# A change to a kernel

A Trainium2 kernel in raw Bass for eight cores. Each change is traced through the code before it is run; then its result is given, and at the end why.

## The inputs

From the reference program:

~~~python
D_MODEL = 1024
BATCH = 8
SEQ = 4096
DEPTH = 1
MEM_LEN = 256
MIX_WIDTH = D_MODEL
A_WIDTH = MIX_WIDTH // 2
B_WIDTH = MIX_WIDTH - A_WIDTH
A_HEADS = 4
A_HEAD_DIM = A_WIDTH // A_HEADS
B_HEADS = 4
CHUNK = 128
CONV_W = 3
IN_A = 2 * A_WIDTH
IN_B = 3 * B_WIDTH
IN_TOTAL = IN_A + IN_B
X_HEADS = 4
X_HEAD_DIM = D_MODEL // X_HEADS
D_FF = ((8 * D_MODEL // 3 + 255) // 256) * 256
EPS = 1e-6
kernel_name = "hybrid_sgu_shortconv_xattn_layer"
def setup_inputs(seed: int = 0) -> dict:
    key = jax.random.key(seed)
    ks = jax.random.split(key, 24)
    f32 = jnp.float32
    nrm = lambda k, shape, scale: jax.random.normal(k, shape, f32) * scale
    gain = lambda k, n: 1.0 + 0.02 * jax.random.normal(k, (n,), f32)
    return {
        "x": jax.random.normal(ks[0], (BATCH, SEQ, D_MODEL), f32),
        "mem": jax.random.normal(ks[1], (BATCH, MEM_LEN, D_MODEL), f32),
        "ln_mix_g": gain(ks[2], D_MODEL),
        "w_in": nrm(ks[3], (D_MODEL, IN_TOTAL), D_MODEL ** -0.5),
        "sgu_ln_g": gain(ks[4], A_WIDTH),
        "sgu_ln_b": nrm(ks[5], (A_WIDTH,), 0.02),
        "w_spatial": nrm(ks[6], (A_HEADS, CHUNK, CHUNK), CHUNK ** -0.5),
        "b_spatial": 1.0 + nrm(ks[7], (A_HEADS, CHUNK), 0.02),
        "conv_w": nrm(ks[8], (CONV_W, B_WIDTH), CONV_W ** -0.5),
        "grp_norm_a": gain(ks[9], A_WIDTH),
        "grp_norm_b": gain(ks[10], B_WIDTH),
        "w_out": nrm(ks[11], (MIX_WIDTH, D_MODEL), MIX_WIDTH ** -0.5),
        "ln_attn_g": gain(ks[12], D_MODEL),
        "ln_mem_g": gain(ks[13], D_MODEL),
        "w_q": nrm(ks[14], (D_MODEL, D_MODEL), D_MODEL ** -0.5),
        "w_kv": nrm(ks[15], (D_MODEL, 2 * D_MODEL), D_MODEL ** -0.5),
        "w_o": nrm(ks[16], (D_MODEL, D_MODEL), D_MODEL ** -0.5),
        "ln_ffn_g": gain(ks[17], D_MODEL),
        "w_gate_up": nrm(ks[18], (D_MODEL, 2 * D_FF), D_MODEL ** -0.5),
        "w_down": nrm(ks[19], (D_FF, D_MODEL), D_FF ** -0.5),
        "ln_final_g": gain(ks[20], D_MODEL),
    }
~~~

## The kernel

This version passes the check below. Parts that the changes do not touch are left out, as marked.

~~~python
import numpy as np
import concourse.bass as bass
import concourse.mybir as mybir
from concourse.bass_utils import run_bass_kernel_spmd
from itertools import count
F32 = mybir.dt.float32
BF16 = mybir.dt.bfloat16
U8 = mybir.dt.uint8
AF = mybir.ActivationFunctionType
ALU = mybir.AluOpType
AX = mybir.AxisListType
D = 1024
# ... lines 13 to 15 left out
MEM = 256
DFF = 2816
KF = DFF // 128
# ... lines 19 to 27 left out
    def wait_ge(self, sem, n):
        if n > self.seen.get(sem.name, 0):
            self.seen[sem.name] = n
            self.e.wait_ge(sem, n)
def build_program():
    nc = bass.Bass("TRN2", target_bir_lowering=False)
    x_d = nc.dram_tensor("x", [128, NS, 8, T], F32, kind="ExternalInput").ap()
    mem_d = nc.dram_tensor("mem", [128, 8, MEM], F32, kind="ExternalInput").ap()
# ... lines 36 to 41 left out
    w_o_d = nc.dram_tensor("w_o", [2, 128, 8, 512], F32, kind="ExternalInput").ap()
# ... lines 43 to 48 left out
    fold_d = nc.dram_tensor("fold", [4, 128, 8, 512], BF16, kind="Internal").ap()
# ... lines 50 to 75 left out
    o_h = alloc(KF * 1024)
# ... lines 77 to 82 left out
    def view(off, dt, *shape):
        n = 1
        for s_ in shape:
            n *= s_
        ap = big[:, off:off + n * (2 if dt == BF16 else 4)].bitcast(dt)
        if len(shape) == 2:
            ap = ap.rearrange("p (a b) -> p a b", a=shape[0])
        elif len(shape) == 3:
            ap = ap.rearrange("p (a b c) -> p a b c", a=shape[0], b=shape[1])
        return ap
# ... lines 93 to 114 left out
    xnA = view(o_xa, BF16, 8, 512)
    xnB = view(o_xb, BF16, 8, 512)
    hb = view(o_h, BF16, KF, 512)
    a = o_scr
    ynb = view(a, BF16, 8, 512)
    vnb = view(a + 8192, BF16, 4, 512)
    ybb = view(a + 12288, F32, 4, 512)
    ub = view(a + 20480, F32, 4, 512)
    vgb = view(a + 28672, F32, 4, 512)
    gcb = view(a + 28672, F32, 2, 512)
    tb = view(a + 32768, F32, 2, 512)
    zb = view(a + 36864, F32, 2, 514)
    pTb = view(a, BF16, 4, 1024)
    pTk = pTb.rearrange("p t (k c) -> p t k c", k=8)
    pb = view(a + 8192, F32, 2, 1024)
# ... lines 130 to 140 stand in the diff
    sq0 = view(a + 32768, BF16, 8, 512)
    hvg = [view(a + 8192 * b, F32, 4, 512) for b in range(2)]
    hub = [view(x2 + 8192 * b, F32, 4, 512) for b in range(2)]
    hyb = [view(a + 16384 + 8192 * b, F32, 4, 512) for b in range(2)]
    hvn = [view(a + 32768 + 4096 * b, BF16, 4, 512) for b in range(2)]
    hyn = [[hvn[b][:, c, :] for c in range(4)] +
           [view(x2 + 4096 * b + 1024 * c, BF16, 512) for c in range(4)] for b in range(2)]
    hp = view(a + 32768, F32, 2, 1024)
    hpn = [view(x2 + 8192 * b, BF16, 4, 1024) for b in range(2)]
# ... lines 150 to 156 stand in the diff
        return ps[:, b * 512:(b + 1) * 512]
    def pair(t):
        b = 4 + 2 * (t % 2)
        return ps[:, b * 512:(b + 2) * 512]
    def sems(names):
        return [nc.alloc_semaphore(n) for n in names.split()]
    (pe_v, pe_u, pe_gc, pe_val, pe_gb, pe_sp, pe_wout, pe_score, pe_tr, pe_vo, pe_gate, pe_up, pe_down, pe_sum,
     pe_E, pe_kv, pe_qk, pe_vof) = sems(
        "pe_v pe_u pe_gc pe_val pe_gb pe_sp pe_wout pe_score pe_tr pe_vo pe_gate pe_up pe_down pe_sum "
        "pe_E pe_kv pe_qk pe_vof")
    (act_sq0, act_r0, act_ln, act_rstd, act_ls, act_gv, act_gu, act_vn, act_gc, act_tap, act_psq, act_p0, act_qsq, act_q0, act_exp, act_tr, act_silu,
     act_kv, act_qk, act_vof, act_gx) = sems(
        "act_sq0 act_r0 act_ln act_rstd act_ls act_gv act_gu act_vn act_gc act_tap act_psq act_p0 act_qsq act_q0 act_exp act_tr act_silu "
        "act_kv act_qk act_vof act_gx")
    (dve_sq0, dve_sx, dve_sf, dve_so, dve_sa, dve_sb, dve_bn, dve_mv, dve_nm, dve_zp, dve_z, dve_t1,
     dve_t2, dve_gb, dve_sm, dve_ga, dve_rw, dve_gx, dve_mx, dve_nb, dve_rc, dve_pn, dve_rv, dve_mul, dve_rd,
     dve_padd, dve_qadd, dve_wt, dve_idb, dve_E, dve_mem, dve_vof) = sems(
        "dve_sq0 dve_sx dve_sf dve_so dve_sa dve_sb dve_bn dve_mv dve_nm dve_zp dve_z dve_t1 "
        "dve_t2 dve_gb dve_sm dve_ga dve_rw dve_gx dve_mx dve_nb dve_rc dve_pn dve_rv dve_mul dve_rd "
        "dve_padd dve_qadd dve_wt dve_idb dve_E dve_mem dve_vof")
# ... lines 177 to 185 left out
    out_fold = sems("out_fold0 out_fold1 out_fold2 out_fold3")
# ... lines 187 to 221 left out
        return 3 + 2 * i if i < NS - 2 else 2 * NS - 2 + (i - NS + 2)
    def p_head(cls, b, c):
        if cls in "ab":
            return 4 * c + 2 * b - 4 + (cls == "a")
        return {"t": 12, "f": 26}[cls] + 7 * b + c - 1
    def p_head_first(cls, b):
        return {"b": 1, "a": 2}[cls] + 2 * b if cls in "ab" else {"t": 5, "f": 7}[cls] + b
    def acc_head(cls, b):
        if b == 0:
            return acc[:, 0 if cls in "at" else 1, :]
        return acc[:, 0, :] if cls == "f" else sg[:, 0 if cls in "at" else 1, :]
    ACB_HEAD = {("a", 0): 0, ("b", 0): 1, ("a", 1): 2, ("b", 1): 3, ("t", 0): 0, ("t", 1): 2, ("f", 0): 1, ("f", 1): 0}
    def in_xn(m):
        return 16 * (m // 3 + (m % 3 == 2))
    def gu_bank(j, hf):
# ... lines 237 to 243 stand in the diff
        @block.tensor
        def _(e):
            pe = Waits(e)
            n_sum = [0]
            def product(out, ws, xk, done, first=None):
                nk = len(ws)
                for k in range(nk):
                    if first is not None:
                        first(k)
                    ins = e.matmul(out, lhsT=ws[k], rhs=xk[k], start=(k == 0), stop=(k == nk - 1))
                ins.then_inc(done, 1)
            def r1(n, k, *shape):
                g = g1(n, k)
                if k >= 8:
                    pe.wait_ge(in_fold[k - 8], 16 * (n - 1))
# ... lines 259 to 273 left out
            def v(n, j):
# ... lines 275 to 279 left out
                product(bank(4 + j), [xnA[:, k, j * 128:(j + 1) * 128] for k in range(8)],
                        [w[:, k, :] for k in range(8)], pe_v)
            def u(n, m):
                w = r1(n, 1, 8, 512)
                pe.wait_ge(act_gv, 4 * n + m + 1)
                product(bank(4 + m), [w[:, k, m * 128:(m + 1) * 128] for k in range(8)], xa, pe_u)
            def gc(n, m):
# ... lines 287 to 289 left out
                elif m == 1:
                    pe.wait_ge(dve_z, 4 * n + 1)
                elif m == 2:
# ... lines 293 to 295 left out
                product(bank((4, 5, 6, 5)[m]), [w[:, k, 0:128] for k in range(8)], xa, pe_gc)
            def val(n, m):
# ... lines 298 to 300 left out
                elif m == 1:
                    pe.wait_ge(dve_gb, 4 * n + 1)
                elif m == 2:
                    pe.wait_ge(dve_gb, 4 * n + 2)
                else:
                    pe.wait_ge(act_gc, 4 * n + 3)
                product(bank((5, 6, 7, 6)[m]), [w[:, k, 128:256] for k in range(8)], xa, pe_val)
            def gb(n, m):
# ... lines 309 to 311 left out
                elif m == 1:
                    pe.wait_ge(dve_sm, 4 * n + 1)
                elif m == 2:
# ... lines 315 to 317 left out
                product(bank((6, 7, 4, 7)[m]), [w[:, k, 256:384] for k in range(8)], xa, pe_gb)
            def sp(n, h):
# ... lines 320 to 322 left out
                elif h == 1:
                    pe.wait_ge(act_gc, 4 * n + 1)
                elif h == 2:
# ... lines 326 to 367 left out
            def wout(n, m):
# ... lines 369 to 371 left out
                elif m % 2:
# ... lines 373 to 378 left out
                mc = (m % 4) * 128
                product(bank(4 + m % 4), [w[:, k, mc:mc + 128] for k in range(8)], [ynb[:, k, :] for k in range(8)],
                        pe_wout, first)
            def score(n, t):
# ... lines 383 to 386 left out
                else:
                    pe.wait_ge(act_exp, 4 * n + t - 1)
# ... lines 389 to 393 left out
                ins.then_inc(pe_score, 1)
# ... lines 395 to 403 left out
            def vo(n, m):
                w = r1(n, 10 + m // 4, 8, 512)
                pe.wait_ge(act_tr, 4 * n + 4)
                if m < 4:
                    pe.wait_ge(act_exp, 4 * n + 4)
                else:
                    pe.wait_ge(dve_rv, 8 * n + m - 3)
                mc = (m % 4) * 128
                product(bank(4 + m % 4), [w[:, k, mc:mc + 128] for k in range(8)], [pTk[:, :, k, :] for k in range(8)],
                        pe_vo)
            def g(i, j):
# ... lines 415 to 419 left out
                for hf, done in ((0, pe_gate), (1, pe_up)):
                    at = 2 * j + hf
                    if j in (9, 10):
                        if i == 0:
                            pe.wait_ge(dve_rv, 16)
                        elif n < NS:
                            pe.wait_ge((dve_gb, act_gc, dve_z, dve_gb)[at - 18], 4 * n + (3 if at == 18 else 4))
                        else:
                            pe.wait_ge(dve_rv, 8 * n)
                    elif at < 3:
                        if i == 0:
                            pe.wait_ge(act_vof, 8)
                            pe.wait_ge(dve_vof, 8)
# ... lines 433 to 437 left out
                    product(bank(gu_bank(j, hf)), [w[:, hf, k, q:q + 128] for k in range(8)], xb, done, scaled)
            def d(i, m):
# ... lines 440 to 443 left out
                product(bank(d_bank(m)), [w[:, k, :] for k in range(KF)], [hb[:, k, :] for k in range(KF)], pe_down,
# ... lines 445 to 463 left out
            def hv(b, j):
                first = None
                if b == 0:
                    pe.wait_ge(dve_sx, 8 * min(j + 1, 3))
                    if j == 0:
                        def first(k):
                            if k == 0:
                                pe.wait_ge(in_wv, 16)
                            elif k == 4:
# ... lines 473 to 480 left out
                product(out, [xn[b][:, k, j * 128:(j + 1) * 128] for k in range(8)], [w[:, k, :] for k in range(8)],
                        pe_v, first)
            def hu(b, m):
# ... lines 484 to 489 left out
                else:
# ... lines 491 to 493 left out
                    else:
                        pe.wait_ge((act_gc, dve_z, dve_gb)[m], 1)
                    out = bank((5, 6, 7, 0)[m])
                product(out, [w[:, k, m * 128:(m + 1) * 128] for k in range(8)], xh[b], pe_u)
            def hgc_(k):
# ... lines 499 to 503 left out
                elif k == 1:
# ... lines 505 to 507 left out
                product(bank(4 if k else 5), [w[:, q, 0:128] for q in range(8)], xh[b], pe_gc)
            def hval(k):
# ... lines 510 to 513 left out
                elif k == 1:
# ... lines 515 to 517 left out
                product(bank(5 if k else 6), [w[:, q, 128:256] for q in range(8)], xh[b], pe_val)
            def hgb(k):
# ... lines 520 to 523 left out
                elif k == 1:
                    pe.wait_ge(act_gu, 6)
                else:
                    pe.wait_ge(dve_gb, k)
                product(bank(6 if k else 7), [w[:, q, 256:384] for q in range(8)], xh[b], pe_gb)
# ... lines 529 to 539 left out
            def hwout(b, m):
# ... lines 541 to 543 left out
                else:
                    pe.wait_ge((act_gc, dve_z, dve_gb, dve_sm)[m], 8)
# ... lines 546 to 550 left out
                mc = (m % 4) * 128
                product(bank(4 + m % 4), [w[:, k, mc:mc + 128] for k in range(8)], hyn[b], pe_wout, first)
            def hscore(b, t):
# ... lines 554 to 557 left out
                else:
                    pe.wait_ge(act_exp, 4 * b + t - 1)
                b2 = pair(t)
                for k in range(8):
                    for hf in range(2):
                        ins = e.matmul(b2[:, hf * 512:(hf + 1) * 512], lhsT=xn[b][:, k, t * 128:(t + 1) * 128],
                                       rhs=qkr[hf][:, k, :], start=(k == 0), stop=(k == 7))
                ins.then_inc(pe_score, 1)
            def htr(b, t):
                pe.wait_ge(dve_pn, 4 * b + t + 1)
                pe.wait_ge(act_tr, 4 * b + t)
                pe.wait_ge(act_ln, n_sum[0])
                pe.wait_ge(dve_idb, 1)
                b3 = bank(3).bitcast(BF16)
                for k in range(8):
# ... lines 573 to 584 stand in the diff
                product(bank(4 + m % 4), [vor[m // 4][:, k, mc:mc + 128] for k in range(8)],
                        [hpk[b][:, :, k, :] for k in range(8)], pe_vo)
            def kv(c):
                w = ring2((0, 1, 4, 5)[c // 4], 8, 512)
                pe.wait_ge(dve_mem, 8)
                if c < 3:
                    pe.wait_ge(act_gv if c else act_gu, 5 + c if c else 8)
                elif c == 8:
                    pe.wait_ge(act_qk, 16)
                elif c % 8 >= 3:
                    pe.wait_ge(act_kv, c - 2)
                mc = (c % 4) * 128
                product(bank(c % 8 % 3)[:, 0:MEM], [w[:, k, mc:mc + 128] for k in range(8)],
                        [memn[:, k, :] for k in range(8)], pe_kv)
            def qk(f):
                half, fc = divmod(f, 8)
                w = ring2(2 + half, 4, 1024)
                pe.wait_ge(act_kv, 8)
                pe.wait_ge(act_qk, f - 2)
                b = bank(f % 3)
                for hh in range(2):
                    for kk in range(2):
                        ins = e.matmul(b[:, hh * 256:(hh + 1) * 256],
                                       lhsT=w[:, hh * 2 + kk, fc * 128:(fc + 1) * 128],
                                       rhs=KVT[:, half * 4 + hh * 2 + kk, :], start=(kk == 0), stop=(kk == 1))
                ins.then_inc(pe_qk, 1)
            def vof(f):
# ... lines 612 to 623 stand in the diff
                for _ in range(n):
                    e.matmul(bank(0)[:, 0:128], lhsT=ones, rhs=ones, start=True, stop=True)
            def warm(out, freed, at, n):
                pe.wait_ge(freed, at)
                pe.wait_ge(dve_wt, 1)
                for _ in range(n):
                    e.matmul(out, lhsT=ones, rhs=wTm.rearrange("p a b -> p (a b)"), start=True, stop=True)
            def rw_sums():
                pe.wait_ge(dve_wt, 1)
                pe.wait_ge(act_ln, 1)
                for h in range(4):
                    ins = e.matmul(bank(3)[:, h * 128:(h + 1) * 128], lhsT=ones, rhs=wTm[:, h, :], start=True,
                                   stop=True)
                ins.then_inc(pe_E, 1)
            pe.wait_ge(pool_ones, 1)
# ... lines 639 to 656 left out
            for k in range(8):
                if k:
                    hgc_(k)
                    if k == 2:
# ... lines 661 to 663 left out
                        e.matmul(bank(3)[:, 0:MEM], lhsT=ones, rhs=acb[:, 2, 0:MEM], start=True,
# ... lines 665 to 669 left out
                if k == 3:
                    warm(bank(3), act_ln, n_sum[0], 6)
                if 3 <= k < 7:
                    kv(2 * k - 6)
                    kv(2 * k - 5)
            sum_head("a", 0, 10)
            for f in range(3):
                qk(f)
            warm(bank(4), act_gc, 8, 7)
            for f in range(3, 6):
                qk(f)
            sum_head("b", 0, 10)
            for f in range(6, 10):
                qk(f)
            sum_head("a", 1, 12)
            for f in range(10, 13):
                qk(f)
            sum_head("b", 1, 12)
            for f in range(13, 16):
                qk(f)
            for m in range(8):
# ... lines 691 to 732 stand in the diff
            sum_head("f", 0, 33)
            for m in range(1, 8):
                hvo(1, m)
            for i in range(NS):
                n = i + 1
                if i == 0:
                    for j in range(8):
                        g(0, j)
                    sum_head("f", 1, 40)
                    g(0, 8)
                    sum_x(2)
                    for j in range(9, 22):
                        g(0, j)
                    for m in range(8):
                        d(0, m)
# ... lines 748 to 770 left out
                sp(n, 0)
                sp(n, 1)
# ... lines 773 to 777 left out
                sp(n, 2)
                sp(n, 3)
# ... lines 780 to 832 left out
        def _(e):
# ... lines 834 to 875 left out
                    square(acc[:, 2, 0:cols], src, act_q0)
                else:
                    k += c - 1
                    act.wait_ge(dve_qadd, k - 1)
                    square(sqq[:, k % 2, 0:cols], src, act_qsq)
            def gv(n, j):
                act.wait_ge(pe_v, 4 * n + j + 1)
                act.wait_ge(dve_z if j < 2 else dve_ga, 4 * n)
                e.activation(out=vgb[:, j, :], in_=bank(4 + j), func=AF.Gelu_apprx_tanh).then_inc(act_gv, 1)
            def gu(n, m):
                act.wait_ge(pe_u, 4 * n + m + 1)
                act.wait_ge(dve_sa, 4 * n)
                act.wait_ge(pe_tr, 4 * n)
                e.activation(out=ub[:, m, :], in_=bank(4 + m), func=AF.Gelu_apprx_tanh).then_inc(act_gu, 1)
            def vn(n, j):
# ... lines 891 to 898 stand in the diff
            def gc(n, m):
                act.wait_ge(pe_gc, 4 * n + m + 1)
                act.wait_ge(dve_z, 4 * n + m - 1)
                if m == 0:
                    act.wait_ge(act_vn, 4 * n + 4)
                e.copy(out=gcb[:, m % 2, :], in_=bank((4, 5, 6, 5)[m])).then_inc(act_gc, 1)
            def tap0(n, m):
                act.wait_ge(dve_z, 4 * n + m + 1)
                act.wait_ge(dve_sb, 4 * n)
                e.activation(out=ybb[:, m, :], in_=zb[:, m % 2, 0:512], func=AF.Copy,
                             scale=cvec[:, C_CW + m:C_CW + m + 1]).then_inc(act_tap, 1)
            def sqb(n, m):
                act.wait_ge(dve_gb, 4 * n + m + 1)
                p_square("b", n, m, ybb[:, m, :])
            def sqa(n, h):
                act.wait_ge(dve_ga, 4 * n + h + 1)
# ... lines 915 to 931 left out
            def exps(n, t):
# ... lines 933 to 938 left out
                ins.then_inc(act_exp, 1)
            def trc(n, t):
                act.wait_ge(pe_tr, 4 * n + t + 1)
                act.wait_ge(pe_vo, 8 * n)
                e.copy(out=pTb[:, t, :], in_=bank(3).bitcast(BF16)).then_inc(act_tr, 1)
# ... lines 944 to 947 left out
            def p_square_head(cls, b, c, src):
                if c == 0:
                    if cls == "t":
                        act.wait_ge(dve_padd, 10 + 2 * b)
                    elif cls == "f":
# ... lines 953 to 970 left out
            def hgcopy(k):
                act.wait_ge(pe_gc, k + 1)
                act.wait_ge(dve_z, k - 1)
                e.copy(out=hgc[:, k % 2, :], in_=bank(4 if k else 5)).then_inc(act_gc, 1)
            def htap0(k):
                m, b = divmod(k, 2)
                act.wait_ge(dve_z, k + 1)
                e.activation(out=hyb[b][:, m, :], in_=hzb[:, k % 2, 0:512], func=AF.Copy,
                             scale=cvec[:, C_CW + m:C_CW + m + 1]).then_inc(act_tap, 1)
            def hsqb(k):
                m, b = divmod(k, 2)
                act.wait_ge(dve_gb, k + 1)
                p_square_head("b", b, m, hyb[b][:, m, :])
            def hsqa(k):
                m, b = divmod(k, 2)
                act.wait_ge(dve_ga, k + 1)
# ... lines 987 to 997 left out
            def hexps(b, t):
# ... lines 999 to 1003 left out
                                       in_=pair(t)[:, h * 256:(h + 1) * 256], func=AF.Exp, bias=nbs[:, s, h:h + 1],
                                       scale=rst[:, b, t:t + 1], accum_out=den[:, t % 2, h:h + 1])
                ins.then_inc(act_exp, 1)
            def htrc(b, t):
                act.wait_ge(pe_tr, 4 * b + t + 1)
                e.copy(out=hpT[b][:, t, :], in_=bank(3).bitcast(BF16)).then_inc(act_tr, 1)
            def kv(c):
                act.wait_ge(pe_kv, c + 1)
                if c == 8:
                    act.wait_ge(pe_qk, 16)
                e.mul(out=KVT[:, c % 8, :], in_=bank(c % 8 % 3)[:, 0:MEM],
                      mul=0.0625 if c < 8 else 1.0).then_inc(act_kv, 1)
            def qk(f):
                act.wait_ge(pe_qk, f + 1)
                act.wait_ge(act_vn, 8)
# ... lines 1019 to 1027 stand in the diff
            for j in range(4):
                hgv(0, j)
            for m in range(4):
                hgu(0, m)
                sqx_head(1, 2 * m)
            rstd(1, D)
            ln(0)
            hgcopy(0)
            htap0(0)
            for j in range(4):
                hvnorm(0, j)
            hsqb(0)
            for j in range(4):
                hgv(1, j)
            hgu(1, 0)
            act.wait_ge(in_mem, 16)
            q_square("mem", 0, 0, memT[:, 0, :], MEM)
            q_square("mem", 0, 1, memT[:, 1, :], MEM)
            for m in range(1, 4):
                hgu(1, m)
                q_square("mem", 0, 2 * m, memT[:, 2 * m, :], MEM)
                q_square("mem", 0, 2 * m + 1, memT[:, 2 * m + 1, :], MEM)
# ... lines 1050 to 1054 left out
            rstd(2, D, 0, MEM)
            hsqa(0)
            for k in range(2, 7):
# ... lines 1058 to 1061 left out
                if 4 <= k < 7:
                    kv(2 * k - 8)
                    kv(2 * k - 7)
            kv(6)
            kv(7)
# ... lines 1067 to 1075 left out
            for f in range(2, 6):
                qk(f)
            rstd(1, 512)
            for f in range(6, 10):
                qk(f)
            rstd(2, 512)
            for f in range(10, 13):
                qk(f)
            act.wait_ge(dve_sa, 4)
            rstd(0, 512)
            for f in range(13, 16):
                qk(f)
            for m in range(8):
                hsqt(0, m)
                hgx(0, m)
# ... lines 1091 to 1128 stand in the diff
            hsqf(1, 0)
            rstd(1, D)
            for m in range(1, 8):
                hsqf(1, m)
            for i in range(NS):
                n = i + 1
                if i == 0:
                    for j in range(8):
                        silu(0, j)
                        sqx(2, j)
                    act.wait_ge(dve_sf, 8)
                    rstd(1, D)
                    rstd(0, D)
                    silu(0, 8)
                    for j in range(9, 22):
                        silu(0, j)
# ... lines 1145 to 1236 left out
        def _(e):
# ... lines 1238 to 1241 left out
            def p_add(cls, n, c):
# ... lines 1243 to 1247 left out
                elif (cls, c) in (("a", 2), ("b", 2)):
# ... lines 1249 to 1268 left out
            def scale_f(n, k, c):
                if n == 0:
                    dve.wait_ge(pe_score, 8)
# ... lines 1272 to 1277 left out
            def scale_x(m, k, c):
                dve.wait_ge(pe_score, 4 * m)
# ... lines 1280 to 1290 left out
            def scales_a(n, k):
                dve.wait_ge(pe_vo, 8 * n)
                for c in range(4):
                    dve.wait_ge(dve_ga, 4 * n + c + 1)
                    scaled(ynb[:, c, :], ub[:, c, :], C_GA + c, 0, k, dve_sa)
            def scales_b(n, k):
                dve.wait_ge(pe_vo, 8 * n)
                for c in range(4):
                    dve.wait_ge(dve_gb, 4 * n + c + 1)
# ... lines 1300 to 1311 left out
            def z(n, m):
                zt = zb[:, m % 2, :]
                dve.wait_ge(act_tap, 4 * n + m - 1)
# ... lines 1315 to 1319 left out
            def taps(n, m):
# ... lines 1321 to 1326 left out
                dve.wait_ge(act_tap, k)
                for jj, done in ((1, dve_t1), (2, dve_t2)):
# ... lines 1329 to 1333 left out
            def gb(n, m):
                dve.wait_ge(pe_gb, 4 * n + m + 1)
                dve.wait_ge(dve_t2, 4 * n + m + 1)
                tt(ybb[:, m, :], bank((6, 7, 4, 7)[m]), ybb[:, m, :], ALU.mult, dve_gb)
            def spg(n, h):
                k = 4 * n + h + 1
                dve.wait_ge(pe_sp, k)
                dve.wait_ge(dve_ga, k - 2)
# ... lines 1342 to 1349 left out
                tt(ub[:, h, :], t, ub[:, h, :], ALU.mult, dve_ga)
# ... lines 1351 to 1359 left out
            def mx(n, t):
                k = 4 * n + t + 1
                dve.wait_ge(pe_score, k)
# ... lines 1363 to 1368 left out
            def pn(n, t):
                k = 4 * n + t + 1
                q = 4 * (n % 2) + t
                src = (hp if n < 2 else pb)[:, t % 2, :]
                dst = (hpn[n] if n < 2 else pnb)[:, t, :]
                dve.wait_ge(act_exp, k)
                e.reciprocal(out=rdn[:, q, :], in_=den[:, t % 2, :]).then_inc(dve_rc, 1)
                dve.wait_ge(dve_rc, k)
                e.tensor_tensor(out=dst.rearrange("p (h m) -> p h m", h=4), in0=src.rearrange("p (h m) -> p h m", h=4),
                                in1=rdn[:, q, :].unsqueeze(2).to_broadcast([128, 4, 256]),
                                op=ALU.mult).then_inc(dve_pn, 1)
            def rv(n, m):
                dve.wait_ge(pe_vo, 8 * n + m + 1)
                xm = xs[:, n % 3, m, :]
                tt(xm, bank(4 + m % 4), xm, ALU.add, dve_rv)
            def mul(i, j):
# ... lines 1385 to 1390 stand in the diff
                xm = xs[:, i % 3, m, :]
                tt(xm, bank(d_bank(m)), xm, ALU.add, dve_rd)
            def p_add_head(cls, b, c):
                k = p_head(cls, b, c)
                dve.wait_ge(act_psq, k + 1)
                if c == 1:
                    dve.wait_ge(act_p0, p_head_first(cls, b))
                else:
                    dve.wait_ge(dve_padd, p_head(cls, b, c - 1) + 1)
                src = acc_head(cls, b)
                last = 3 if cls in "ab" else 7
                tt(acb[:, ACB_HEAD[cls, b], :] if c == last else src, src, sqp[:, k % 2, :], ALU.add, dve_padd)
            def sqx_head(b):
                for c in range(1, 8, 2):
                    dve.wait_ge(in_xq[b][c // 2], 16)
# ... lines 1406 to 1417 left out
            def hz(k):
                m, b = divmod(k, 2)
                zt = hzb[:, k % 2, :]
                dve.wait_ge(act_tap, k - 1)
                if b:
                    dve.wait_ge(dve_zp, 2 * k)
                elif k == 0:
# ... lines 1425 to 1428 left out
                tt(zt[:, 2:514], bank(5 if k else 6), hgc[:, k % 2, :], ALU.mult, dve_z)
            def htaps(k):
                m, b = divmod(k, 2)
                zt = hzb[:, k % 2, :]
# ... lines 1433 to 1436 left out
                dve.wait_ge(act_tap, k + 1)
                for jj, done in ((1, dve_t1), (2, dve_t2)):
# ... lines 1439 to 1443 left out
            def hgb(k):
                m, b = divmod(k, 2)
                dve.wait_ge(pe_gb, k + 1)
                dve.wait_ge(dve_t2, k + 1)
                tt(hyb[b][:, m, :], bank(6 if k else 7), hyb[b][:, m, :], ALU.mult, dve_gb)
            def hspg(k):
                h, b = divmod(k, 2)
                dve.wait_ge(pe_sp, k + 1)
                dve.wait_ge(dve_ga, k - 1)
                dve.wait_ge(dve_E, 4)
                t = htb[:, k % 2, :]
# ... lines 1455 to 1458 left out
                dve.wait_ge(dve_sm, k + 1)
                dve.wait_ge(act_gu, 4 * b + h + 1)
                tt(hub[b][:, h, :], t, hub[b][:, h, :], ALU.mult, dve_ga)
            def hscales_a(b, k):
                s = 0 if b == 0 else 2
                dve.wait_ge(pe_sp, 7 + b)
                for c in range(4):
                    scaled(hyn[b][c], hub[b][:, c, :], C_GA + c, s, k, dve_sa)
            def hscales_b(b, c, k):
                s = 1 if b == 0 else 0
                dve.wait_ge(dve_sa, 4)
                scaled(hyn[b][4 + c], hyb[b][:, c, :], C_GB + c, s, k, dve_sb)
            def hrw(b, m):
                dve.wait_ge(pe_wout, 8 * b + m + 1)
                xm = xs[:, b, m, :]
# ... lines 1474 to 1482 stand in the diff
            dve.wait_ge(pool_id, 1)
            e.tensor_copy(out=idb, in_=ident).then_inc(dve_idb, 1)
            dve.wait_ge(pool_wt, 4)
            e.tensor_copy(out=wTm, in_=wTf).then_inc(dve_wt, 1)
            for j in range(4):
                st(0, j)
            dve.wait_ge(pe_E, 1)
            dve.wait_ge(in_bsp, 16)
            for h in range(4):
                e.scalar_tensor_tensor(out=E[:, h, :], in0=bank(3)[:, h * 128:(h + 1) * 128],
                                       scalar=cvec[:, C_BLN + h:C_BLN + h + 1], in1=bspb[:, h, :], op0=ALU.mult,
                                       op1=ALU.add).then_inc(dve_E, 1)
            sqx_head(1)
            scales_x_head(1, rstd())
            ln(0)
# ... lines 1498 to 1502 left out
            for c in range(1, 8):
                q_add("mem", 0, c, MEM)
            ln(1)
            k_mem = rstd()
            for k in range(8):
# ... lines 1508 to 1518 left out
                if k == 2:
                    for c in range(8):
                        scaled(memn[:, c, :], memT[:, c, :], C_MEM + c, 2, k_mem, dve_mem, MEM)
# ... lines 1522 to 1526 left out
                hscales_b(0, c, k)
            hscales_a(1, rstd())
            k = rstd()
            for m in range(8):
                hrw(0, m)
                if m < 4:
                    hscales_b(1, m, k)
                if m > 1:
                    p_add_head("t", 0, m - 1)
            for m in range(8):
                hrw(1, m)
                if m == 0:
                    p_add_head("t", 0, 7)
                elif m > 1:
                    p_add_head("t", 1, m - 1)
            p_add_head("t", 1, 7)
# ... lines 1543 to 1567 stand in the diff
                    p_add_head("f", 0, m - 1)
            p_add_head("f", 0, 7)
            rv(1, 0)
            k = rstd()
            rv(1, 1)
            for m in range(2, 8):
                if m < 4:
                    scale_f(0, k, 2 * m - 4)
                    scale_f(0, k, 2 * m - 3)
                else:
                    scale_f(0, k, m)
                rv(1, m)
                p_add_head("f", 1, m - 1)
            p_add_head("f", 1, 7)
            for i in range(NS):
                n = i + 1
# ... lines 1584 to 1726 left out
        def _(e):
# ... lines 1728 to 1730 left out
            def load2(i, k):
                q = g2(i, k)
                if k < 11:
                    e.dma_start(out=slot2(q, 2, 8, 256), in_=w_gu_d[k]).then_inc(in_r2[q % 3], 16)
                else:
                    e.dma_start(out=slot2(q, KF, 128), in_=w_dn_d[k - 11]).then_inc(in_r2[q % 3], 16)
# ... lines 1737 to 1747 left out
            def once(g, src, *shape):
                e.dma_start(out=slot2(g, *shape), in_=src).then_inc(in_r2[g % 3], 16)
# ... lines 1750 to 1766 left out
            once(0, w_k_d[0], 8, 512)
            pool.wait_ge(pe_v, 8)
            load_cv(0, 1)
            once(1, w_k_d[1], 8, 512)
            pool.wait_ge(pe_u, 8)
            load_cv(0, 2)
            pool.wait_ge(dve_mem, 8)
            once(2, w_qT_d[0], 4, 1024)
            pool.wait_ge(pe_gb, 2)
            load_cv(0, 3)
            pool.wait_ge(pe_kv, 4)
            once(3, w_qT_d[1], 4, 1024)
            pool.wait_ge(pe_gb, 4)
            load_wo(0, 0)
            pool.wait_ge(pe_gb, 6)
            load_wo(0, 1)
            pool.wait_ge(pe_kv, 8)
            once(4, w_v_d[0], 8, 512)
            pool.wait_ge(pe_qk, 8)
# ... lines 1786 to 1801 stand in the diff
            load2(0, 2)
            for k in range(6, 9):
                pool.wait_ge(pe_up, 2 * k - 10)
                load2(0, k)
            pool.wait_ge(pe_up, 8)
            load_vu(2, 0)
            pool.wait_ge(pe_up, 10)
            load_vu(2, 1)
            pool.wait_ge(pe_up, 12)
            load_cv(2, 0)
            for k in range(9, 14):
                pool.wait_ge(pe_up, 2 * k - 4)
                load2(0, k)
            for k in range(14, 19):
                pool.wait_ge(pe_down, k - 13)
                load2(0, k)
            for k in range(3):
                pool.wait_ge(pe_down, 6 + k)
                load2(1, k)
            for i in range(1, NS):
                n = i + 1
                mix = n < NS
                if not mix:
                    for k in range(6, 19):
# ... lines 1826 to 1831 left out
                        else:
                            load2(i, k)
# ... lines 1834 to 1840 left out
                load2(i, 3)
# ... lines 1842 to 1845 left out
                load2(i, 4)
# ... lines 1847 to 1850 left out
                load2(i, 5)
# ... lines 1852 to 1854 left out
                for k in range(6, 14):
                    pool.wait_ge(pe_up, 22 * i + 2 * k - 4)
                    load2(i, k)
                for k in range(14, 17):
                    pool.wait_ge(pe_down, 8 * i + k - 13)
                    load2(i, k)
                pool.wait_ge(pe_score, 4 * n + 4)
# ... lines 1862 to 1865 left out
                for k in range(17, 19):
                    pool.wait_ge(pe_down, 8 * i + k - 13)
                    load2(i, k)
                pool.wait_ge(pe_vo, 8 * n + 4)
                if n + 1 < NS:
                    load_vu(n + 1, 1)
                    pool.wait_ge(pe_down, 8 * i + 6)
                    load2(i + 1, 0)
                    pool.wait_ge(pe_vo, 8 * n + 8)
                    load_cv(n + 1, 0)
                    for k in range(1, 3):
                        pool.wait_ge(pe_down, 8 * i + 6 + k)
                        load2(i + 1, k)
                else:
# ... lines 1880 to 1882 left out
                    for k in range(3, 6):
                        pool.wait_ge(pe_down, 8 * i + 3 + k)
                        load2(n, k)
        @block.sync
        def _(e):
            sp = Waits(e)
            def x_load(m):
                e.dma_start(out=xs[:, m % 3], in_=x_d[:, m]).then_inc(in_x[m % 3], 16)
            def fold_load(n, k):
                q = g1(n, 8 + k)
                sp.wait_ge(out_fold[k], 16)
                e.dma_start(out=slot1(q, 8, 512), in_=fold_d[k]).then_inc(in_fold[k], 16)
            e.dma_start(out=cvec, in_=cvec_d).then_inc(in_cvec, 16)
            for b in range(2):
                for q in range(4):
                    e.dma_start(out=xs[:, b, 2 * q:2 * q + 2, :],
                                in_=x_d[:, b, 2 * q:2 * q + 2, :]).then_inc(in_xq[b][q], 16)
                if b == 0:
                    e.dma_start(out=wTf, in_=wspT_d).then_inc(in_wsp, 16)
                    e.dma_start(out=bspb, in_=bspb_d).then_inc(in_bsp, 16)
                    sp.wait_ge(in_wv, 16)
            e.dma_start(out=memT, in_=mem_d).then_inc(in_mem, 16)
            sp.wait_ge(act_qk, 8)
# ... lines 1906 to 1917 stand in the diff
                e.dma_start(out=y_d[:, i - 1], in_=xs[:, (i - 1) % 3]).then_inc(out_y[(i - 1) % 3], 16)
                if n == NS:
                    break
                sp.wait_ge(pe_gb, 4 * n + 4)
                fold_load(n, 0)
                sp.wait_ge(pe_wout, 8 * n + 4)
                fold_load(n, 1)
                if i + 2 < NS:
                    sp.wait_ge(out_y[(i - 1) % 3], 16 * ((i - 1) // 3 + 1))
                    x_load(i + 2)
                sp.wait_ge(pe_wout, 8 * n + 8)
                fold_load(n, 2)
                sp.wait_ge(pe_score, 4 * n + 4)
                fold_load(n, 3)
            for c in range(4):
                sp.wait_ge(dve_so, 8 * NS - 6 + 2 * c)
                e.dma_start(out=y_d[:, NS - 1, 2 * c:2 * c + 2, :],
                            in_=xs[:, (NS - 1) % 3, 2 * c:2 * c + 2, :]).then_inc(out_yl[c], 16)
            for b in range(3):
                sp.wait_ge(out_y[b], 16 * len(range(b, NS - 1, 3)))
            for c in range(4):
                sp.wait_ge(out_yl[c], 16)
    return nc
def _host_layout(inputs):
# ... lines 1942 to 1972 left out
    for b in range(8):
        d = dict(shared)
        d["x"] = f(x[b].reshape(NS, T, 8, 128).transpose(3, 0, 2, 1))
        d["mem"] = f(mem[b].reshape(MEM, 8, 128).transpose(2, 1, 0))
# ... lines 1977 to 1985 left out
~~~

## The check

Each version is built for the chip and then run in the instruction-level simulator with its race detector on. The run must end, and the outputs must be finite and agree with the reference within bounds. A version can fail by a data race, a semaphore race, a deadlock, NaN or inf, wrong values, a read of memory that it has not written, or a refusal by the build. The simulator fills memory that was never written with NaN and refuses most reads of bytes that still belong to an earlier tile.

## Change 1, to the kernel above

~~~diff
--- before.py
+++ after.py
@@ -130,11 +130,11 @@
     pnb = view(a + 16384, BF16, 4, 1024)
     x2 = o_x + 2 * 16384
     memT = view(o_r2 + 2 * SLOT, F32, 8, MEM)
-    memn = view(o_h, BF16, 8, MEM)
-    KVT = view(o_h + 4096, BF16, 8, MEM)
-    hgc = view(o_h + 8192, F32, 2, 512)
-    htb = view(o_h + 12288, F32, 2, 512)
-    hzb = view(o_h + 16384, F32, 2, 514)
+    hgc = view(o_h, F32, 2, 512)
+    htb = view(o_h + 4096, F32, 2, 512)
+    hzb = view(o_h + 8192, F32, 2, 514)
+    memn = view(o_h + 14336, BF16, 8, MEM)
+    KVT = view(o_h + 18432, BF16, 8, MEM)
     ident = view(a + 24576, F32, 128)
     wTf = view(a + 25088, F32, 4, 128)
     bspb = view(a + 27136, F32, 4, 128)
@@ -150,7 +150,7 @@
     hpT = [view(a + 16384 + 8192 * b, BF16, 4, 1024) for b in range(2)]
     hpk = [t.rearrange("p t (k c) -> p t k c", k=8) for t in hpT]
     qkr = [view(a + k * 8192, BF16, 8, 512) for k in range(2)]
-    vor = qkr
+    vor = [view(o_h + k * 8192, BF16, 8, 512) for k in range(2)]
     xn = [xnA, xnB]
     ps = nc.alloc_psum_tensor("ps", [128, 4096], F32)
     def bank(b):
@@ -237,7 +237,6 @@
         if j in (9, 10):
             return 4 + 2 * (j - 9) + hf
         return (2 * j + hf - (4 if j > 10 else 0)) % 3
-    VOF_BANK = (0, 1, 2, 4, 5)
     def d_bank(m):
         return (40 + m) % 3
     with nc.Block() as block:
@@ -573,12 +572,11 @@
                     ins = e.transpose(b3[:, k * 128:(k + 1) * 128], hpn[b][:, t, k * 128:(k + 1) * 128], idb)
                 ins.then_inc(pe_tr, 1)
             def hvo(b, m):
-                pe.wait_ge(act_vof, 8)
-                pe.wait_ge(dve_vof, 8)
+                pe.wait_ge(act_vof, 4 * (m // 4) + 4)
+                pe.wait_ge(dve_vof, 4 * (m // 4) + 4)
                 pe.wait_ge(act_tr, 4 * b + 4)
                 if b == 0 and m < 4:
-                    pe.wait_ge(act_exp, 8)
-                    pe.wait_ge(dve_vof, 8)
+                    pe.wait_ge(act_exp, 7 + m // 2)
                 else:
                     pe.wait_ge(dve_rv, 8 * b + m - 3)
                 mc = (m % 4) * 128
@@ -612,12 +610,10 @@
                 half, hm = divmod(f, 8)
                 h, mc = hm // 2, hm % 2
                 w = ring2(6 + half, 8, 512)
-                pe.wait_ge(act_kv, 16)
-                if f >= 5:
-                    pe.wait_ge(act_vof if f % 2 else dve_vof, (f - 5) // 2 + 1)
-                elif f >= 3:
-                    pe.wait_ge(act_exp, 7)
-                product(bank(VOF_BANK[f % 5]), [KVT[:, h * 2 + kk, mc * 128:(mc + 1) * 128] for kk in range(2)],
+                pe.wait_ge(act_kv, 12 + 4 * half)
+                if f >= 3:
+                    pe.wait_ge(dve_vof if f % 2 == 0 else act_vof, (f - 3) // 2 + 1)
+                product(bank(f % 3), [KVT[:, h * 2 + kk, mc * 128:(mc + 1) * 128] for kk in range(2)],
                         [w[:, h * 2 + kk, :] for kk in range(2)], pe_vof)
             def warm_first(n):
                 pe.wait_ge(pool_ones, 1)
@@ -691,42 +687,50 @@
                 hwout(0, m)
             for m in range(4):
                 hwout(1, m)
+                kv(8 + m)
             pe.wait_ge(dve_padd, 19)
             sum_tokens(ACB_HEAD["t", 0])
             for m in range(4, 8):
                 hwout(1, m)
-            kv(8)
+                kv(8 + m)
             hscore(0, 0)
-            kv(9)
+            vof(0)
             hscore(0, 1)
-            kv(10)
+            vof(1)
             pe.wait_ge(dve_padd, 26)
             sum_tokens(ACB_HEAD["t", 1])
             hscore(0, 2)
             htr(0, 0)
-            kv(11)
+            vof(2)
+            vof(3)
             hscore(0, 3)
             htr(0, 1)
-            kv(12)
+            vof(4)
+            vof(5)
             hscore(1, 0)
             htr(0, 2)
-            kv(13)
+            vof(6)
+            vof(7)
             hscore(1, 1)
             htr(0, 3)
-            kv(14)
+            vof(8)
+            vof(9)
             hscore(1, 2)
             htr(1, 0)
-            kv(15)
+            vof(10)
+            vof(11)
             hscore(1, 3)
             htr(1, 1)
-            for f in range(8):
-                vof(f)
+            vof(12)
+            vof(13)
+            hvo(0, 0)
             htr(1, 2)
-            for f in range(8, 16):
-                vof(f)
+            hvo(0, 1)
+            vof(14)
+            vof(15)
+            hvo(0, 2)
             htr(1, 3)
-            warm(bank(6), act_exp, 8, 6)
-            for m in range(8):
+            for m in range(3, 8):
                 hvo(0, m)
             hvo(1, 0)
             pe.wait_ge(act_tr, 8)
@@ -891,8 +895,8 @@
                 act.wait_ge(dve_nm, n + 1)
                 act.wait_ge(pe_sp, 4 * n)
                 if n == 2:
-                    act.wait_ge(out_fold[2], 16)
-                    act.wait_ge(out_fold[3], 16)
+                    act.wait_ge(out_fold[0], 16)
+                    act.wait_ge(out_fold[1], 16)
                 act.wait_ge(dve_pn, 4 * n)
                 e.activation(out=vnb[:, j, :], in_=vgb[:, j, :], func=AF.Identity,
                              bias=nmr[:, n % 2, j:j + 1], scale=sdv[:, n % 2, j:j + 1]).then_inc(act_vn, 1)
@@ -1019,9 +1023,11 @@
                 e.copy(out=qkr[f // 8][:, f % 8, :], in_=bank(f % 3)).then_inc(act_qk, 1)
             def vof(f):
                 act.wait_ge(pe_vof, f + 1)
-                act.wait_ge(pe_score, 8)
-                act.wait_ge(out_fold[f // 8], 16)
-                e.copy(out=vor[f // 8][:, f % 8, :], in_=bank(VOF_BANK[f % 5])).then_inc(act_vof, 1)
+                act.wait_ge(dve_t2, 8)
+                act.wait_ge(dve_ga, 8)
+                if f >= 14:
+                    act.wait_ge(pe_kv, 16)
+                e.copy(out=vor[f // 8][:, f % 8, :], in_=bank(f % 3)).then_inc(act_vof, 1)
             for c in range(0, 8, 2):
                 sqx_head(0, c)
             rstd_first()
@@ -1091,38 +1097,36 @@
             for m in range(4):
                 hsqt(1, m)
                 hgx(1, m)
+                kv(8 + m)
             rstd(0, D, 0, 4, rst[:, 0, :])
             for m in range(4, 8):
                 hsqt(1, m)
                 hgx(1, m)
-            kv(8)
-            kv(9)
+                kv(8 + m)
             hexps(0, 0)
-            kv(10)
+            vof(0)
             hexps(0, 1)
             rstd(0, D, 0, 4, rst[:, 1, :])
             hexps(0, 2)
             htrc(0, 0)
-            kv(11)
+            vof(2)
             hexps(0, 3)
             htrc(0, 1)
-            kv(12)
+            vof(4)
             hexps(1, 0)
             htrc(0, 2)
-            kv(13)
+            vof(6)
             hexps(1, 1)
             htrc(0, 3)
-            kv(14)
+            vof(8)
             hexps(1, 2)
             htrc(1, 0)
-            kv(15)
+            vof(10)
+            htrc(1, 1)
             hexps(1, 3)
-            htrc(1, 1)
-            for f in range(0, 8, 2):
-                vof(f)
+            vof(12)
             htrc(1, 2)
-            for f in range(8, 16, 2):
-                vof(f)
+            vof(14)
             htrc(1, 3)
             for m in range(8):
                 hsqf(0, m)
@@ -1385,6 +1389,9 @@
                 dve.wait_ge(pe_up, 22 * i + j + 1)
                 dve.wait_ge(act_silu, 22 * i + j + 1)
                 dve.wait_ge(pe_down, 8 * i)
+                if i == 0 and j == 0:
+                    dve.wait_ge(out_fold[2], 16)
+                    dve.wait_ge(out_fold[3], 16)
                 tt(hb[:, j, :], bank(gu_bank(j, 1)), sg[:, j % 2, :], ALU.mult, dve_mul)
             def rd(i, m):
                 dve.wait_ge(pe_down, 8 * i + m + 1)
@@ -1474,9 +1481,12 @@
                 tt(xm, bank(4 + m % 4), xm, ALU.add, dve_rw)
             def vof(f):
                 dve.wait_ge(pe_vof, f + 1)
-                dve.wait_ge(pe_score, 8)
-                dve.wait_ge(out_fold[f // 8], 16)
-                e.tensor_copy(out=vor[f // 8][:, f % 8, :], in_=bank(VOF_BANK[f % 5])).then_inc(dve_vof, 1)
+                dve.wait_ge(dve_gb, 8)
+                dve.wait_ge(dve_ga, 8)
+                dve.wait_ge(act_tap, 8)
+                if f >= 14:
+                    dve.wait_ge(pe_kv, 16)
+                e.tensor_copy(out=vor[f // 8][:, f % 8, :], in_=bank(f % 3)).then_inc(dve_vof, 1)
             dve.wait_ge(in_cvec, 16)
             sqx_head(0)
             scales_x_head(0, rstd())
@@ -1543,25 +1553,29 @@
             rt()
             mx(0, 0)
             mx(0, 1)
+            vof(1)
             pn(0, 0)
             mx(0, 2)
+            vof(3)
             pn(0, 1)
             mx(0, 3)
+            vof(5)
             pn(0, 2)
             rt()
             mx(1, 0)
+            vof(7)
             pn(0, 3)
             mx(1, 1)
+            vof(9)
             pn(1, 0)
             mx(1, 2)
+            vof(11)
             pn(1, 1)
             mx(1, 3)
+            vof(13)
             pn(1, 2)
-            for f in range(1, 8, 2):
-                vof(f)
             pn(1, 3)
-            for f in range(9, 16, 2):
-                vof(f)
+            vof(15)
             for m in range(8):
                 rv(0, m)
                 if m > 1:
@@ -1786,16 +1800,16 @@
             once(5, w_v_d[1], 8, 512)
             pool.wait_ge(pe_qk, 16)
             once(6, w_o_d[0], 8, 512)
+            pool.wait_ge(pe_kv, 12)
+            once(7, w_o_d[1], 8, 512)
+            pool.wait_ge(pe_kv, 16)
+            load2(0, 0)
             pool.wait_ge(pe_gb, 8)
             lend(0, 3)
             pool.wait_ge(pe_wout, 12)
             lend(0, 4)
             pool.wait_ge(pe_wout, 16)
             lend(0, 5)
-            pool.wait_ge(pe_kv, 12)
-            once(7, w_o_d[1], 8, 512)
-            pool.wait_ge(pe_kv, 16)
-            load2(0, 0)
             pool.wait_ge(pe_vof, 8)
             load2(0, 1)
             pool.wait_ge(pe_vof, 16)
@@ -1906,12 +1920,14 @@
             e.dma_start(out=fold_d[0], in_=qkr[0]).then_inc(out_fold[0], 16)
             sp.wait_ge(act_qk, 16)
             e.dma_start(out=fold_d[1], in_=qkr[1]).then_inc(out_fold[1], 16)
+            sp.wait_ge(act_vof, 4)
+            sp.wait_ge(dve_vof, 4)
+            e.dma_start(out=fold_d[2], in_=vor[0]).then_inc(out_fold[2], 16)
+            sp.wait_ge(act_vof, 8)
+            sp.wait_ge(dve_vof, 8)
+            e.dma_start(out=fold_d[3], in_=vor[1]).then_inc(out_fold[3], 16)
             sp.wait_ge(pe_tr, 8)
             x_load(2)
-            for k in range(2):
-                sp.wait_ge(act_vof, 4 * k + 4)
-                sp.wait_ge(dve_vof, 4 * k + 4)
-                e.dma_start(out=fold_d[2 + k], in_=vor[k]).then_inc(out_fold[2 + k], 16)
             for i in range(1, NS):
                 n = i + 1
                 sp.wait_ge(dve_so, 8 * i)
~~~

### Trace

1. The hunks, in order.
- Views: hgc, htb, hzb move to o_h+0, +4096, +8192; memn to +14336, KVT to +18432.
- `vor` moves from `qkr` to o_h and o_h+8192.
- VOF_BANK goes; PE `vof` uses bank f%3 with new waits on act_kv, act_vof and dve_vof.
- PE `hvo` has smaller waits on act_vof, dve_vof and act_exp.
- PE order: kv(8..15) goes between the hwout(1,m), and vof between the hscore and htr calls; warm(bank 6) is gone.
- ACT `vn` at n == 2 waits for out_fold 0 and 1 instead of 2 and 3. ACT `vof` has new waits, and the ACT order changes.
- DVE `mul` waits for out_fold 2 and 3; DVE `vof` has new waits and order.
- Pool: once(7) and load2(0,0) move ahead of the lends.
- Sync: fold_d 2 and 3 are stored before x_load(2).

2. Layout. o_h holds 22*1024 = 22528 bytes. hgc 0–4096, htb 4096–8192, hzb 8192 + 2*514*4 = 12304, memn 14336–18432, KVT 18432–22528. Everything fits, with no overlap among these five.

3. Does vor overwrite live data? vor[0] covers hgc and htb. vor[1] covers 8192–16384, so hzb and the first four memn chunks.
- The memn overlap begins at 14336 = 8192 + 6*1024, which is f = 14, and both engines have `if f >= 14: wait_ge(pe_kv, 16)`.
- hgc and hzb: ACT waits dve_t2 8, and the taps wait act_tap, which follows dve_z. DVE waits dve_gb 8 (after dve_t2 8) and act_tap 8.
- htb: both wait dve_ga 8.

The overlaps are covered.

4. Do hb writes meet vor? `mul(0,0)` waits out_fold[2] and [3], which finish the DMA reads. The PE reads of vor in hvo precede the g products, and MATMULs complete in program order (the Trainium skill, TensorE page), so pe_up implies them. At n == 2 vnb (a+8192) lies in qkr[1]; ACT waits out_fold 0 and 1, the stores that read qkr. The write to ynb follows through dve_ga and the spatial products. Closed.

5. Ring2 slots: once(7) takes slot 1, last used by once(4) for kv 8..11, released by pe_kv 12. load2(0,0) comes next, after pe_kv 16, which releases once(5). The lends now come later, and their text is left out, but kv's weights are queued before them, so the kv products do not wait on a lend.

6. The kv banks, c%8%3: kv(8) 0, kv(9) 1, kv(10) 2, kv(11) 0, kv(12) 1, kv(13) 2, kv(14) 0, kv(15) 1. `pe.wait_ge(act_kv, c - 2)` for c = 11 is 9, so kv(8) is evacuated; for c = 15 it is 13, so kv(12) is evacuated. After PE issues kv(15), PE therefore knows act_kv >= 13 and no more.

7. Then vof. Its first wait is `pe.wait_ge(act_kv, 12 + 4 * half)`, 12 for f = 0..7, already satisfied; for f < 3 there is no other wait apart from the weights.
- vof(0) writes bank 0, last written by kv(14). ACT's `e.mul(out=KVT[:, 6, :], in_=bank(0)...)` makes act_kv 15.
- vof(1) writes bank 1, last written by kv(15), whose read makes act_kv 16.
- vof(2) writes bank 2, last written by kv(13), whose read makes act_kv 14.

Each needed count exceeds 13. Question: does anything between supply it?

8. Between kv(15) and vof(0) there is only hscore(0,0). Its body writes pair(0), banks 4 and 5, and its first-tile waits are left out (lines 554 to 557). The data it needs are xn[0], qkr and banks 4 and 5. xn[0] was finished by hgx(0,·), before any kv(8+m) on ACT. The banks are released by DVE hrw(1,4) and hrw(1,5). DVE's hrw(1,5) sits after p_add_head("t",1,3), tied to ACT hsqt(1,3), which precedes kv(11). None of these dependencies reaches ACT's kv(14).

9. vof(1) follows hscore(0,1), which needs banks 6 and 7, released by hrw(1,7). That comes after p_add_head("t",1,5), tied to hsqt(1,5), before kv(13). ACT kv(15) comes after hgx(1,7), later still. dve_padd 26 is awaited only before sum_tokens("t",1), after vof(1). That wait covers vof(2), since hsqt(1,7) follows kv(13) and kv(14) on ACT's FIFO, but not the first two.

10. The operands: half selects the w_o half, while h = hm//2 runs 0..3 within each half, so f = 4..7 read KVT[4..7], which need act_kv 13 to 16. The wait of 12 does not match. vof(3) waits act_vof 1, and ACT's vof(0) is queued behind kv(15); with ScalarE strict FIFO, f >= 3 sits behind those writes. f = 0..2 read KVT 0..3, complete at 12. So the operand side is ordered through vof(0), and the bank side for f = 0 and 1 stays open.

11. Banks for f >= 3: vof(3) bank 0, after ACT vof(0): act_vof 1. vof(4) bank 1, after DVE vof(1): dve_vof 1. vof(14) bank 2, after DVE vof(11): dve_vof 6. vof(15) bank 0, after ACT vof(12): act_vof 7. All match.

12. Deadlock? ACT hexps(1,3) sits behind htrc(1,1), which needs PE htr(1,1), which needs pn(1,1), behind DVE vof(11); PE issues vof(11) earlier. PE vof(13) needs act_vof 6, ACT vof(10), queued before htrc(1,1). htr(1,2) needs pn(1,2), behind DVE vof(13), issued earlier on PE. No cycle appears.

13. hvo: m = 0, 1 use banks 4 and 5, last held by score(1,2): act_exp 7. m = 2, 3 use 6 and 7: act_exp 8. vor halves: counts 4 and 8 match the even and odd split. The sync stores use the same counts.

14. Forecast: the first fault is PE vof(0) overwriting PSUM bank 0 (and vof(1) bank 1) with no visible order against ACT's reads of kv(14) and kv(15). The Trainium skill's PSUM page says a TensorE write meeting another engine's read in one bank and quadrant is a collision, not arbitrated. The race detector should report it even if timing happens to separate the accesses. The reservation is the unseen start of hscore, whose evident needs do not close the gap.

Verdict before the run: it fails with a data race (chance of passing: 14 in 100).

### Result

The version failed with a data race.

~~~text
PsumBankConflict: PSUM bank conflict (core 0): PE WRITE(ps) and the earlier Activation READ(ps) both use PSUM bank 0, partitions 0-31, and nothing orders them: the earlier instruction is Activation instruction #157 and engine PE is only synchronized with Activation instructions through #151.
Prior Instruction I-9485 : ACT Activation out=[dt.bfloat16@big_set+60480:[[106176, 128], [1, 256]]] in=[dt.float32@ps_set:[[4096, 128], [1, 256]], 0, 1, 0] func=ActivationFunctionType.Identity  update:S[act_kv]++1
Current Instruction I-986 :  PE Matmult out=[dt.float32@ps_set:[[4096, 128], [1, 512]]] in=[dt.bfloat16@big_set+73280:[[106176, 128], [1, 512]], dt.bfloat16@big_set+58944:[[106176, 128], [1, 128]]] start_tensor_calc=True stop_tensor_calc=False tile_size=(128, 128) tile_position=(0, 0) 
~~~

## Trying a fix

Step 7 found this. The PE Matmult is vof(0), writing bank 0; Activation #157 is kv(14)'s read, 6*256 elements beyond KVT[0] at 58944. PE knows only #151, kv(12), from act_kv 13. A wait for 16 covers kv(14) and vof(1)'s bank 1.

~~~diff
--- before.py
+++ after.py
@@ -611,5 +611,5 @@
                 h, mc = hm // 2, hm % 2
                 w = ring2(6 + half, 8, 512)
-                pe.wait_ge(act_kv, 12 + 4 * half)
+                pe.wait_ge(act_kv, 16)
                 if f >= 3:
                     pe.wait_ge(dve_vof if f % 2 == 0 else act_vof, (f - 3) // 2 + 1)
~~~

Count 16 places every kv read of banks 0 to 2, and every KVT write, before vof(0). ACT queues kv(15) ahead of hexps(0, 0) and its own vof(0), and PE has issued kv(15) already, so no cycle appears. The moved views and later bank counts recount cleanly. The remaining risk is a second fault hidden behind the first, likely in a left-out line around the reordered scores or the ring loads. Chance of passing: 84 in 100.

The patched version passed the check.

The pass confirms that ordering ACT's kv evacuations before `vof(0)` removes the conflict; the patched version was not run on a chip. The patch cures the fault. It asks slightly more than the banks need: `vof(0)` needs 15 and `vof(2)` needs 14. So it gives up the half-dependent count and the overlap of `vof(0)` with the read of `kv(15)`. From f = 3 the ACT queue already gave that order. No hidden second fault appeared.

## Why change 1 failed

The deciding rule, from the message and the Trainium skill's PSUM page, is that two engines on one bank and quadrant must be ordered. A count that covers a product's operands need not cover the last reader of its target bank. Before change 1, `pe.wait_ge(act_kv, 16)` stood in `vof` and covered both for `vof(0)` to `vof(2)`, which wrote banks 0 to 2 there too. The page says the hardware does not arbitrate, so an overlap could corrupt data on a chip; whether they would overlap was not run.

The trace in hindsight. Steps 6 to 8 decided it: PE knows act_kv 13, the wait asks 12, `kv(14)` needs 15, and hscore(0,0) supplies nothing. The counts in steps 9 to 11 and 13 recount correctly. The second exposure that step 7 named, `vof(1)` against the read of `kv(15)` in bank 1 (16 needed), was not reported by the failing run, which shows the first conflict only; the patched version removes it with the same wait of 16. The failing result settles the doubt in steps 8 and 14 about the unseen start of hscore: it does not order `kv(14)`. Step 8 rested on left-out lines for hscore, hgx and hsqt, and step 5 on the left-out lend and g2.

To carry over. When products move behind other work that shares PSUM banks, take each wait count from the last reader of the target bank as well as from the operands, and check the first trips that skip the loop's own wait.
